# A change to a kernel

A Trainium2 kernel in raw Bass. Each change is traced through the code before it is run; then its result is given, and at the end why.

## The inputs

From the reference program:

~~~python
D_MODEL = 2048
BATCH = 1
SEQ = 256
DEPTH = 1
GRID_W = 64
NA_HEAD_DIM = 64
NA_WIDTH = D_MODEL // 2
NA_HEADS = NA_WIDTH // NA_HEAD_DIM
NA_WIN_ROWS = 8
NA_WIN_COLS = 16
HG_KEY_DIM = 128
HG_VAL_DIM = 128
HG_WIDTH = D_MODEL // 2
HG_HEADS = HG_WIDTH // HG_VAL_DIM
HG_KEY_WIDTH = HG_HEADS * HG_KEY_DIM
HG_CHUNK = 64
N_BRANCHES = 2
NORM_EPS = 1e-6
IN_COLS = 4 * NA_WIDTH + 3 * HG_KEY_WIDTH + 2 * HG_WIDTH + N_BRANCHES * D_MODEL
kernel_name = "hybrid_natten_hgrn2_gated_merge_encoder"
_drawn_inputs = setup_inputs
def setup_inputs(seed: int = 0) -> dict:
    key = jax.random.key(seed)
    ks = jax.random.split(key, 11)
    f32 = jnp.float32
    nrm = lambda k, s: jax.random.normal(k, s, f32)
    x = nrm(ks[0], (BATCH, SEQ, D_MODEL))
    norm_pre_w = 1.0 + 0.02 * nrm(ks[1], (DEPTH, D_MODEL))
    w_in = nrm(ks[2], (DEPTH, D_MODEL, IN_COLS)) * D_MODEL ** -0.5
    b_gate = 0.02 * nrm(ks[3], (DEPTH, N_BRANCHES * D_MODEL))
    na_rel_bias = 0.1 * nrm(ks[4], (DEPTH, NA_HEADS, 2 * NA_WIN_ROWS - 1, 2 * NA_WIN_COLS - 1))
    hg_lb_logits = 0.5 * nrm(ks[5], (DEPTH + 1, 2, HG_KEY_WIDTH))
    hg_norm_w = 1.0 + 0.02 * nrm(ks[6], (DEPTH, HG_WIDTH))
    w_branch = nrm(ks[7], (DEPTH, NA_WIDTH + HG_WIDTH, D_MODEL)) * NA_WIDTH ** -0.5
    w_out = nrm(ks[8], (DEPTH, D_MODEL, D_MODEL)) * D_MODEL ** -0.5
    norm_post_w = 1.0 + 0.02 * nrm(ks[9], (DEPTH, D_MODEL))
    return {"x": x, "norm_pre_w": norm_pre_w, "w_in": w_in, "b_gate": b_gate,
            "na_rel_bias": na_rel_bias, "hg_lb_logits": hg_lb_logits, "hg_norm_w": hg_norm_w,
            "w_branch": w_branch, "w_out": w_out, "norm_post_w": norm_post_w}
def setup_inputs(seed=0):
    import zlib
    import numpy as np
    out = dict(_drawn_inputs(seed))
    spreads = {}
    factors = {'b_gate': 8.0, 'na_rel_bias': 12.269, 'hg_norm_w': 11.446, 'norm_post_w': 11.275}
    for name, (base, spread) in spreads.items():
        noise = np.random.default_rng([zlib.crc32(name.encode()), seed]).standard_normal(out[name].shape)
        drawn = base * np.exp(spread * noise) if base else spread * noise
        out[name] = __import__('jax').numpy.asarray(drawn.astype(out[name].dtype))
    for name, factor in factors.items():
        out[name] = (out[name] * factor).astype(out[name].dtype)
    return out
~~~

## The kernel

This version passes the check below. Parts that the changes do not touch are left out, as marked.

~~~python
from contextlib import ExitStack
import concourse.bass as bass
from concourse import mybir
ALU = mybir.AluOpType
ACT = mybir.ActivationFunctionType
AX = mybir.AxisListType
F32 = mybir.dt.float32
F32R = mybir.dt.float32r
U32 = mybir.dt.uint32
P = 128
T = 256
D = 2048
KT = D // P
NG = 8
# ... lines 15 to 22 left out
EPS = 1e-6
NEG = -1e30
IN_SLOTS = 10
TAIL_GATES = (24, 25, 27, 28, 29, 30, 26, 31)
I_SLOTS = (30, 31)
TAIL = len(TAIL_GATES)
PRE_BLOCKS = 4
N_PRE = 4 * PRE_BLOCKS
M_IN = NG * IN_SLOTS + TAIL
N_IN = N_PRE + M_IN
N_BR = D // P
LAST_BLOCK = 3
RAW = 4
# ... lines 36 to 38 left out
EARLY_LEVELS, LATE_LEVELS = (0, 1, 2), (3, 4, 5, 6)
# ... lines 40 to 57 left out
    def settle(self, engine, but=0):
# ... lines 59 to 61 left out
def encoder_layer(nc, x, norm_pre_w, w_in, b_gate, band_bias, hg_lb_logits, hg_norm_w, w_branch,
                  w_out, norm_post_w, out):
# ... lines 64 to 66 left out
    with ExitStack() as ctx:
# ... lines 68 to 72 left out
        branch_hl = sb("branch_hl", [P, 2 * NG, 2 * T], F32R)
# ... lines 74 to 78 left out
        x_tok = big[:, 0:16, :].rearrange("p (t a) c -> p t (a c)", t=2)
        o_tok = big[:, 16:32, :].rearrange("p (t a) c -> p t (a c)", t=2)
# ... lines 81 to 109 left out
        ssq = small2[:, 32:40]
        ssum, msq, rstd = small2[:, 40:42], small2[:, 42:44], small2[:, 44:46]
# ... lines 112 to 115 left out
        post_w = wide[:, :, :].rearrange("p a b -> p (a b)")
        psum = ctx.enter_context(nc.psum_tensor("psum", [P, 8, 512], F32))
        bank = [psum[:, i, :] for i in range(8)]
        ps_scores = psum[:, 0:2, 0:2 * BAND]
        ps_o, ps_tr = bank[2:4]
        ps_proj, ps_lvl = bank[4:6], bank[6:8]
# ... lines 122 to 128 left out
        turn_bank = (None, *bank[1:4], bank[7], bank[0], bank[6], bank[1])
        first_turned = (bank[0], bank[6])
        ps_norm, ps_vec = bank[4][:, 0:KT], bank[7][:, 0:72]
# ... lines 132 to 142 left out
        half_used = sem("half_used")
        part_ready = sem("part_ready")
        tile_out = sem("tile_out")
# ... lines 146 to 164 left out
        pv_done, nz_tanh = sem("pv_done"), sem("nz_tanh")
# ... lines 166 to 168 left out
        dec_ready, lvl_done, lvl_taken = sem("dec_ready"), sem("lvl_done"), sem("lvl_taken")
# ... lines 170 to 176 left out
        tail_landed, block_sq, out_taken = sem("tail_landed"), sem("block_sq"), sem("out_taken")
        fin_step, msq2_ready, rstd2_ready = sem("fin_step"), sem("msq2_ready"), sem("rstd2_ready")
# ... lines 179 to 184 left out
        def grid_rows(ap, t):
            return ap[0].rearrange("(r u c) d -> u c r d", r=ROWS, u=2)[t]
        def store(engine, t, c):
            engine.dma_start(grid_rows(out, t)[:, :, c * 512:(c + 1) * 512],
                             o_tok[:, t, c * 512:(c + 1) * 512]).then_inc(out_stored, 16)
# ... lines 190 to 197 left out
            return n, n % RAW, raw_count(n // RAW, n % RAW)
        def token_tiles(home, c, t):
            first = big[:, 12 * c + home, t * P:(t + 1) * P]
            return bass.AP(first.tensor, first.offset, [list(first.ap[0]), [3 * T, 4], [1, P]])
        def by_columns(ap):
            return ap.rearrange("p (c r) -> p r c", r=ROWS)
        def by_rows(ap):
            return ap.rearrange("p (r c) -> p r c", r=ROWS)
        def turned_square(r, j):
            before, behind = r == 0 and j == 0, r == 2 and j == 3
            u0, halves = (1, 1) if before else (0, 1 if behind else 2)
            key_square = (j + r - 1) % 4
            src = prob[SQ * j:SQ * (j + 1), 0:SQ]
            src = bass.AP(src.tensor, src.offset + u0 * BAND + r * SQ,
                          [list(src.ap[0]), [2 * BAND, 2], [BAND, halves], [1, SQ]])
            kt, column = (0, 4) if before else (1, 0) if behind else (0, j)
# ... lines 214 to 219 stand in the diff
            return ap[:, bass.ds(i, 1)].rearrange("p a b -> p (a b)")
        def block_columns(ap, c):
            return ap[:, 512 * c:512 * (c + 1)] if isinstance(c, int) else ap[:, bass.ds(c * 512, 512)]
        def column(ap, i):
            return ap[:, i:i + 1] if isinstance(i, int) else ap[:, bass.ds(i, 1)]
        def both_tiles(ap):
            return bass.AP(ap.tensor, ap.offset, [list(ap.ap[0]), [3 * P, 2], [1, P]])
        blk = ctx.enter_context(nc.Block())
        @blk.sync
        def _(sp):
            def load(r, src, n):
                wait(sp, lo_ready, n * 2 - 2 * RAW + 2)
                dst = raw[:, r, :]
                k = src.shape[1]
                sp.dma_start(dst.rearrange("p (k c) -> p k c", k=k), src).then_inc(raw_landed[r], 16)
            def load_bias(g):
# ... lines 236 to 256 left out
            def load_x(first_k, last_k, t, landed):
                cols = slice(first_k * P, last_k * P)
                sp.dma_start(x_tok[:, t, cols], grid_rows(x, t)[:, :, cols]).then_inc(landed, 16)
            def early(n):
# ... lines 261 to 280 left out
            early(2)
            for t in range(2):
                sp.wait_ge(x_landed[1][t], 16)
            for n in range(3, N_PRE):
                early(n)
            for g in range(NG):
                group(g)
            for t in range(TAIL):
                col = GATE_TILE + TAIL_GATES[t]
                n, r, _ = place(NG, t)
                load(r, w_in_v[:, :, col * P:col * P + P], n)
            for jj in range(0, N_BR // RAW):
                for r in range(RAW):
                    load(r, w_branch_v[:, :, bass.ds(jj * (RAW * P) + r * P, P)], jj * RAW + (N_IN + r))
            for c in range(0, 4):
                for r in range(4):
                    load(r, w_out_v[:, 4 * r:4 * r + 4, bass.ds(c * 512, 512)], c * RAW + (N_IN + N_BR + r))
# ... lines 298 to 302 left out
        def _(pool):
# ... lines 304 to 322 left out
            nc.gpsimd.tensor_tensor(rstd, msq, neg_half.to_broadcast([P, 2]), ALU.pow).then_inc(rstd_ready, 1)
# ... lines 324 to 327 left out
                nc.gpsimd.memset(hg[:, 2:4, :], 1.0).then_inc(ones_set, 1)
            def power(g):
                pool.wait_ge(ms_ready, g + 1)
                nc.gpsimd.tensor_tensor(hg_rst, hg_ms, neg_half.to_broadcast([P, 2]), ALU.pow).then_inc(rst_ready, 1)
            set_ones(0)
            for g in range(1, NG):
                set_ones(g)
                power(g - 1)
            power(NG - 1)
            def out_power(t):
                pool.wait_ge(msq2_ready, t + 1)
                nc.gpsimd.tensor_tensor(rstd[:, t:t + 1], msq[:, t:t + 1], neg_half, ALU.pow).then_inc(rstd2_ready, 1)
            def add_scaled(i):
                t, c = SHARED_BLOCKS[i]
                pool.wait_ge(scaled, i + 1)
                v = block_columns(o_tok[:, t, :], c)
# ... lines 344 to 351 stand in the diff
            def split_hi(n, r, landed, h):
                if isinstance(n, int) and n == 1:
                    for k in range(2):
                        act.wait_ge(first_landed[FIRST_K + 2 * h + k], 16)
                elif h == 0:
                    act.wait_ge(raw_landed[r], landed)
                wait(act, half_used, n * 2 + h - HALVES + 1)
                nc.scalar.activation(w_hi[:, (2 * r + h) % HALVES, :], raw[:, r, 1024 * h:1024 * (h + 1)],
                                     ACT.Copy).then_inc(hi_ready, 1)
            def split_tile(n, r, landed):
                split_hi(n, r, landed, 0)
                split_hi(n, r, landed, 1)
            def split_next(n, n4, r):
                r1, c1 = (r + 1) % RAW, n4 + (r + 1) // RAW
                split_tile(n + 1, r1, raw_count(c1, r1))
            def take_part(n, b):
                act.wait_ge(half_used, n * 2 + 2)
                nc.scalar.activation(part[:, b, :], ps_proj[b][:, T:2 * T], ACT.Copy).then_inc(part_ready, 1)
            def gate_tanh(i, g, s):
                act.wait_ge(tile_out, made(g, s))
                v = at(gates, i)
                nc.scalar.activation(v, v, ACT.Tanh, scale=0.5, bias=column(half_bg, i)).then_inc(gate_ready, 1)
            def tanh_half(v, g, s, semaphore):
                act.wait_ge(tile_out, made(g, s))
                nc.scalar.activation(v[0], v[1], ACT.Tanh, scale=0.5).then_inc(semaphore, 1)
            def exp_heads(g):
                act.wait_ge(max_ready, g + 1)
                for i in range(4):
                    v = prob[:, i * BAND:(i + 1) * BAND]
                    nc.scalar.activation(v, v, ACT.Exp, bias=nmax[:, i:i + 1],
                                         accum_out=rsum[:, i:i + 1]).then_inc(exp_ready, 1)
# ... lines 383 to 395 left out
                    gate_tanh(g * 3 + 2, g, NSLOT_G2)
            def out_square(g):
                act.wait_ge(hg_out, g + 1)
                for i in range(2):
                    nc.scalar.activation(o_sq[:, i * P:(i + 1) * P], ps_tr[:, i * P:(i + 1) * P], ACT.Square,
                                         accum_out=hg_ss[:, i:i + 1]).then_inc(ss_done, 1)
            def out_scale(g):
                act.wait_ge(rst_ready, g + 1)
                for i in range(2):
                    nc.scalar.activation(o_h[:, i * P:(i + 1) * P], ps_tr[:, i * P:(i + 1) * P], ACT.Copy,
                                         scale=hg_rst[:, i:i + 1]).then_inc(o_scaled, 1)
            def hgrn_hi(g):
                act.wait_ge(ob_ready, g + 1)
                nc.scalar.activation(at(branch_hl, g + NG)[:, 0:T], o_h, ACT.Copy).then_inc(ob_hi, 1)
            def previous(g, s):
                if s == 0:
# ... lines 412 to 420 stand in the diff
            def group(g, first):
                for s in range(IN_SLOTS):
                    split_tile(*place(g, s + 1))
                    if first and s == 0:
                        take_block(PRE_BLOCKS - 1)
                    if not first:
                        previous(g, s)
                    attention(g, s)
                    take_part(place(g, s)[0], s % 2)
            def first_split_hi(k):
                act.wait_ge(first_landed[k], 16)
                nc.scalar.activation(w_hi[:, k // 2, 512 * (k % 2):512 * (k % 2) + 512],
                                     raw[:, 0, 512 * k:512 * (k + 1)],
                                     ACT.Copy).then_inc(hi_ready if k % 2 else first_w_hi, 1)
            def first_hi(t):
                act.wait_ge(xt_done, t + 1)
                for k in range(2):
                    nc.scalar.activation(x_hl[:, k, t * P:(t + 1) * P], first_turned[t][:, k * P:(k + 1) * P], ACT.Copy,
                                         scale=norm_w[:, k:k + 1]).then_inc(xhi_ready, 1)
            def x_hi(k):
                act.wait_ge(xt_done, k // 2 + 2)
                nc.scalar.activation(x_hl[:, k, 0:T], turn_bank[k // 2][:, (k % 2) * T:(k % 2 + 1) * T], ACT.Copy,
                                     scale=norm_w[:, k:k + 1]).then_inc(xhi_ready, 1)
            def square(side):
                wait(act, ss_ready, 2 * side)
                for t in range(2):
# ... lines 447 to 449 left out
                    nc.scalar.activation(squares[t], x_tok[:, t, side * (D // 2):(side + 1) * (D // 2)], ACT.Square,
                                         accum_out=ssq[:, 2 * side + t:2 * side + t + 1]).then_inc(ss_ready, 1)
            def take_block(c):
                act.wait_ge(half_used, 8 * (c + 1))
                if c == 0:
                    act.wait_ge(rstd_ready, 1)
                for t in range(2):
                    src = bank[4 + 2 * (c % 2) + t].rearrange("p (g c) -> p g c", g=4)
                    nc.scalar.activation(token_tiles(V_HOME if c < 2 else I_HOME, c % 2, t), src, ACT.Copy,
                                         scale=rstd[:, t:t + 1]).then_inc(block_taken, 1)
            def act_hi(i):
                act.wait_ge(xs_ready, i + 1)
                nc.scalar.activation(act_hl[:, 2 * i:2 * i + 2, 0:T], x_pair[i % 2], ACT.Copy).then_inc(act_hi_ready, 1)
# ... lines 463 to 469 left out
            nc.scalar.activation(norm_w, ps_norm, ACT.Copy).then_inc(norm_ready, 1)
# ... lines 471 to 483 left out
            nc.scalar.activation(vec[:, 0:72], ps_vec, ACT.Copy).then_inc(vec_ready, 1)
# ... lines 485 to 492 left out
            for n in range(2, N_PRE):
                split_tile(*early_place(n + 1))
                if n % 4 == 0:
                    take_block(n // 4 - 1)
                if n == 5:
                    act.wait_ge(lbm_ready, 1)
                    nc.scalar.activation(lb0, lb0, ACT.Exp)
                    nc.scalar.activation(lb1, lb1, ACT.Exp).then_inc(lbe_ready, 1)
                if 7 <= n < 15:
                    act_hi(n - 7)
            for g in range(NG):
                group(g, g == 0)
            for t in range(TAIL):
                split_tile(*place(NG, t + 1))
                if t > 0:
# ... lines 508 to 515 stand in the diff
                nc.scalar.activation(part[:, 0, :], ps_proj[b][:, T:2 * T], ACT.Copy).then_inc(part_ready, 1)
                act.wait_ge(half_used, n * 2 + 2)
                nc.scalar.activation(part[:, 1, :], ps_lvl[b][:, T:2 * T], ACT.Copy).then_inc(part_ready, 1)
            def split_y(j, b):
# ... lines 520 to 530 stand in the diff
            for jj in range(1, N_BR // RAW):
                for r in range(RAW):
                    n = jj * RAW + (N_IN + r)
                    split_next(n, jj + N_IN // RAW, r)
# ... lines 535 to 549 stand in the diff
            for r in range(RAW - 1):
                split_next(LAST_BLOCK * RAW + N_IN + N_BR + r, LAST_BLOCK + (N_IN + N_BR) // RAW, r)
# ... lines 552 to 565 stand in the diff
                store(act, t, c)
        @blk.vector
        def _(dve):
            take_s = Steps(take_step, LEVELS - 2)
            na_s, hg_s, ob_s = Steps(na_step, 3), Steps(hg_step, 2 * 2 + 1 + 2 * (LEVELS - 1)), Steps(ob_step, 1)
            def split_lo(n, r, h):
                dve.wait_ge(hi_ready, n * 2 + h + 1)
                i = (2 * r + h) % HALVES
                nc.vector.tensor_tensor(w_lo[:, i, :], raw[:, r, 1024 * h:1024 * (h + 1)],
                                        w_hi[:, i, :].bitcast(F32), ALU.subtract).then_inc(lo_ready, 1)
            def split_tile(n, r):
                split_lo(n, r, 0)
                split_lo(n, r, 1)
            def split_next(n, r):
                split_tile(n + 1, (r + 1) % RAW)
            def take_tile(g, s, dst):
# ... lines 582 to 584 left out
                if dst is f_in or dst is suf_b or dst is hq:
                    dst, src, prt = by_rows(dst), by_columns(src), by_columns(prt)
                nc.vector.tensor_tensor(dst, src, prt, ALU.add).then_inc(tile_out, 1)
            def scores_and_max(g, near):
                dve.wait_ge(s_done, g + 1)
                if near:
                    take_s.resume(g - 1)
                    dve.wait_ge(lvl_taken, g * 3 - 2)
                dve.wait_ge(bias_landed, (g + 1) * 16)
                nc.vector.scalar_tensor_tensor(out=prob.rearrange("p (a k) -> p a k", a=2), in0=ps_scores,
                                               scalar=HEAD ** -0.5, in1=bias[:, :, :],
                                               op0=ALU.mult, op1=ALU.add).then_inc(s_taken, 1)
# ... lines 597 to 600 left out
                nc.vector.tensor_reduce(nmax, prob.rearrange("p (i k) -> p i k", i=4), AX.X, ALU.max,
# ... lines 602 to 604 left out
            def normalise(g, near):
# ... lines 606 to 615 left out
                na_s.done(nc.vector.tensor_tensor(v, v, each, ALU.mult))
# ... lines 617 to 626 left out
            def gate_constants(v, keep, key, semaphore, g, direction):
                dve.wait_ge(semaphore, g + 1)
                i = g + 8 * direction
                hg_s.done(nc.vector.tensor_scalar(key, v, column(half_shut, i), column(half_open, i),
                                                  ALU.mult, ALU.add))
                hg_s.done(nc.vector.tensor_scalar(keep, v, column(half_open, i), column(mid, i), ALU.mult, ALU.add))
            def sides(left, right, half, left_at=0, right_at=None, spread=1):
                start = left.offset + left_at
                step = right.offset + (half if right_at is None else right_at) - start
                return bass.AP(left.tensor, start, [list(left.ap[0]), [2 * half, T // (2 * half)], [step, 2], [spread, half]])
            def grow(half, taken=None):
                if taken is not None:
                    take_s.settle(dve)
                hg_s.done(nc.vector.tensor_tensor(sides(suf_f, pre_b, half), sides(suf_f, pre_b, half),
                                                  sides(pre_f, suf_b, half, 2 * half - 1, 0, 0), ALU.mult))
                if taken is not None:
                    take_near(taken)
                hg_s.settle(dve)
                hg_s.done(nc.vector.tensor_tensor(sides(suf_b, pre_f, half), sides(suf_b, pre_f, half),
                                                  sides(suf_b, pre_f, half, half, half - 1, 0), ALU.mult))
            def decayed(g, level, taken=None):
# ... lines 648 to 654 left out
                nc.vector.tensor_tensor(sides(q_out, q_out, half), sides(hq, hq, half), sides(suf_b, pre_f, half), ALU.mult)
                nc.vector.tensor_tensor(sides(k_out, k_out, half), sides(key_f, key_b, half),
                                        sides(suf_f, pre_b, half), ALU.mult).then_inc(dec_ready, 1)
# ... lines 658 to 662 left out
            def take_near(level):
# ... lines 664 to 670 left out
                if level == last:
                    ins.then_inc(lvl_taken, 1)
                else:
                    take_s.done(ins)
            def last_near():
                dve.wait_ge(lvl_done, NG * 3 - 1)
                dve.wait_ge(lvl_taken, NG * 3 - 2)
# ... lines 678 to 683 left out
            def take_far(g):
                dve.wait_ge(lvl_done, g * 3 + 3)
                nc.vector.tensor_copy(scores_t[:, P:3 * P], ps_tr[:, 0:T]).then_inc(lvl_taken, 1)
            def attention(g, s, first=False):
# ... lines 688 to 699 left out
                if s == 6:
# ... lines 701 to 704 left out
                    hg_s.done(nc.vector.tensor_tensor(key_s, key_f, key_b, ALU.add))
                    dve.wait_ge(tile_out, made(g, NSLOT_HQ))
# ... lines 707 to 712 left out
                if s == 9:
# ... lines 714 to 716 left out
                    na_s.done(nc.vector.scalar_tensor_tensor(out=na_th, in0=na_th, scalar=1.0, in1=na_z,
                                                             op0=ALU.add, op1=ALU.mult))
                    take_near(0)
                    dve.wait_ge(pv_done, g + 1)
                    take_s.settle(dve)
                    na_s.settle(dve)
                    nc.vector.scalar_tensor_tensor(out=na_th, in0=na_th, scalar=0.5, in1=ps_o[:, 0:T], op0=ALU.mult,
                                                   op1=ALU.mult).then_inc(oa_ready, 1)
# ... lines 725 to 729 left out
            def mean_square(g):
                dve.wait_ge(ss_done, g * 2 + 2)
                nc.vector.tensor_scalar(hg_ms, hg_ss, 1.0 / P, EPS, ALU.mult, ALU.add).then_inc(ms_ready, 1)
            def hgrn_out(g):
                ob_s.begin(g)
                dve.wait_ge(hz_tanh, g + 1)
                ob_s.done(nc.vector.scalar_tensor_tensor(out=hth, in0=hth, scalar=1.0, in1=hz, op0=ALU.add,
                                                         op1=ALU.mult))
                ob_s.settle(dve)
                ob_s.end()
                dve.wait_ge(o_turned, g + 1)
                nc.vector.scalar_tensor_tensor(out=o_h, in0=ps_tr[:, T:2 * T], scalar=column(half_hgw, g), in1=hth,
                                               op0=ALU.mult, op1=ALU.mult).then_inc(ob_ready, 1)
            def hgrn_lo(g):
                dve.wait_ge(ob_hi, g + 1)
                nc.vector.tensor_tensor(at(branch_hl, g + NG)[:, T:2 * T], o_h,
                                        at(branch_hl, g + NG)[:, 0:T].bitcast(F32), ALU.subtract).then_inc(ob_lo, 1)
            def previous(g, s):
                if s == 0:
                    hg_s.resume(g - 1)
                    take_s.resume(g - 1)
                    decayed(g - 1, 3, 2)
                    decayed(g - 1, 4)
                if s == 1:
                    decayed(g - 1, 5)
                    decayed(g - 1, 6)
                    attention_lo(g - 1)
                if s == 2:
                    decayed(g - 1, 7)
                    hg_s.end()
                if s == 8:
                    hgrn_out(g - 1)
                if s == 9:
                    hgrn_lo(g - 1)
# ... lines 764 to 769 left out
            def gate_set_up():
# ... lines 771 to 774 left out
                nc.vector.tensor_scalar(half_bg, vec[:, 32:64], 0.5, None, ALU.mult)
                nc.vector.tensor_scalar(half_hgw, vec[:, 64:72], 0.5, None, ALU.mult).then_inc(vec_ready, 1)
                dve.wait_ge(lbe_ready, 1)
                link(nc.vector.tensor_tensor(lb_r, lb0, lb1, ALU.add))
                link(nc.vector.reciprocal(lb_r, lb_r))
                link(nc.vector.tensor_tensor(lb0, lb0, lb_r, ALU.mult))
                link(nc.vector.tensor_tensor(lb1, lb1, lb_r, ALU.mult))
                link(nc.vector.tensor_scalar(half_open, lb1, 0.5, None, ALU.mult))
                nc.vector.tensor_scalar(half_shut, lb1, -0.5, None, ALU.mult)
                link(nc.vector.tensor_tensor(mid, lb0, half_open, ALU.add))
            def level_masks():
                dve.wait_ge(const_step, 2 + 14)
                for level in range(1, 7):
# ... lines 788 to 790 left out
                    else:
                        ins = nc.vector.tensor_scalar(same, same, -1.0, 1.0, ALU.mult, ALU.add)
# ... lines 793 to 795 left out
            def group(g, first):
                for s in range(IN_SLOTS):
                    split_tile(*place(g, s + 1)[0:2])
                    if not first:
                        previous(g, s)
# ... lines 801 to 804 left out
            def first_lo(t):
                dve.wait_ge(xhi_ready, 2 * t + 2)
                for k in range(2):
                    nc.vector.scalar_tensor_tensor(out=x_hl[:, k, T + t * P:T + (t + 1) * P],
# ... lines 809 to 811 left out
                                                   op0=ALU.mult, op1=ALU.subtract).then_inc(xn_ready, 1)
            def x_lo(k):
                dve.wait_ge(xhi_ready, k - k % 2 + 4)
                nc.vector.scalar_tensor_tensor(out=x_hl[:, k, T:2 * T],
                                               in0=turn_bank[k // 2][:, (k % 2) * T:(k % 2 + 1) * T],
                                               scalar=norm_w[:, k:k + 1], in1=x_hl[:, k, 0:T].bitcast(F32),
                                               op0=ALU.mult, op1=ALU.subtract).then_inc(xn_ready, 1)
            def rstd_set_up():
                dve.wait_ge(ss_ready, 4)
                link(nc.vector.tensor_tensor(ssum, ssq[:, 0:2], ssq[:, 2:4], ALU.add))
                nc.vector.tensor_scalar(msq, ssum, 1.0 / D, EPS, ALU.mult, ALU.add).then_inc(msq_ready, 1)
            def make_turner():
                dve.wait_ge(rstd_ready, 1)
                dve.wait_ge(const_step, 5)
                for t in range(2):
                    nc.vector.tensor_scalar(turner[:, t, :], block[:, 0, :], rstd[:, t:t + 1], None,
                                            ALU.mult).then_inc(turner_ready, 1)
            def scale_pair(i):
# ... lines 830 to 832 left out
                nc.vector.tensor_tensor(v, x_hl[:, 2 * i:2 * i + 2, 0:T].bitcast(F32),
                                        x_hl[:, 2 * i:2 * i + 2, T:2 * T].bitcast(F32), ALU.add).then_inc(xs_step, 1)
                dve.wait_ge(xs_step, i + 1)
                nc.vector.tensor_tensor(v, v, rows, ALU.mult).then_inc(xs_ready, 1)
# ... lines 837 to 866 left out
                    rstd_set_up()
                if n == 3:
                    level_masks()
                if n == 4:
                    make_turner()
                if n == 5:
                    gate_set_up()
                    dve.wait_ge(rows_ready, 1)
                if 7 <= n < 15:
                    act_lo(n - 7)
                if 6 <= n < 14:
                    scale_pair(n - 6)
            for g in range(NG):
                group(g, g == 0)
            for t in range(TAIL):
                split_tile(*place(NG, t + 1)[0:2])
# ... lines 883 to 894 stand in the diff
                ya, yb = hz, hth
                for i, (y, ps) in enumerate(((ya, ps_proj[b]), (yb, ps_lvl[b]))):
                    dve.wait_ge(part_ready, j * 2 + (M_IN + i + 1))
                    nc.vector.tensor_tensor(y, ps[:, 0:T], part[:, i, :], ALU.add).then_inc(y_step, 1)
                for i, y in enumerate((ya, yb)):
                    dve.wait_ge(y_step, j * 4 + i + 1)
                    nc.vector.scalar_tensor_tensor(out=y, in0=at(gates, j + N_BR * i), scalar=1.0, in1=y,
                                                   op0=ALU.add, op1=ALU.mult).then_inc(y_step, 1)
                dve.wait_ge(y_step, j * 4 + 4)
                nc.vector.tensor_tensor(y_sums[b], ya, yb, ALU.add).then_inc(y_sum, 1)
            def split_y(j, b):
                dve.wait_ge(y_hi, j + 1)
                nc.vector.scalar_tensor_tensor(out=at(act_hl, j)[:, T:2 * T], in0=y_sums[b], scalar=0.5,
                                               in1=at(act_hl, j)[:, 0:T].bitcast(F32), op0=ALU.mult,
                                               op1=ALU.subtract).then_inc(y_ready, 1)
            for r in range(RAW):
                split_next(N_IN + r, r)
# ... lines 912 to 914 left out
            for jj in range(1, N_BR // RAW):
                for r in range(RAW):
                    split_next(jj * RAW + (N_IN + r), r)
                    split_y(jj * RAW + (r - 1), (r - 1) % 2)
                    merge(r % 2, jj * RAW + r)
            split_y(N_BR - 1, 1)
            def weigh(c, t):
                dve.wait_ge(block_sq, c * 2 + t + 1)
                nc.vector.tensor_tensor(at(psum, c * 2 + t), at(psum, c * 2 + t),
                                        block_columns(post_w, c), ALU.mult).then_inc(out_taken, 1)
            for c in range(0, LAST_BLOCK):
                for r in range(RAW):
                    split_next(c * RAW + (N_IN + N_BR + r), r)
                dve.wait_ge(tail_landed, 3 * 16)
                for t in range(2):
# ... lines 930 to 954 stand in the diff
                    dve.wait_ge(out_taken, 8)
                add_residual(1, c)
        @blk.tensor
        def _(pe):
            def project(n, r, sums, operand, between):
                def half(h):
                    return (2 * r + h) % HALVES, [(8 * h + kk, slice(kk * P, (kk + 1) * P)) for kk in range(8)]
                whole = sums[0] is sums[1]
                for h in range(2):
                    pe.wait_ge(hi_ready, n * 2 + h + 1)
                    if h == 1 and not whole:
                        between()
                    i, blocks = half(h)
                    for k, w in blocks:
                        nc.tensor.matmul(sums[h][:, :], w_hi[:, i, w], operand[:, k, :], start=k == 0 if whole else k % 8 == 0,
# ... lines 970 to 972 left out
                for h in range(2):
# ... lines 974 to 978 left out
                    ins.then_inc(half_used, 1)
# ... lines 980 to 984 left out
            def turn_x(first_k, last_k, t, landed):
                pe.wait_ge(landed, 16)
                for k in range(first_k, last_k):
                    ins = nc.tensor.transpose(turned(k, t), x_tok[:, t, k * P:(k + 1) * P], block[:, 0, :])
# ... lines 989 to 993 left out
            def first_products(k, t):
# ... lines 995 to 998 left out
                nc.tensor.matmul(bank[4 + t], hi, w_hi[:, k // 2, w], start=(k == 0), stop=False)
                nc.tensor.matmul(bank[4 + t], lo, w_hi[:, k // 2, w], start=False, stop=False)
                pe.wait_ge(lo_ready if k % 2 else first_w_lo, k // 2 + 1)
                return nc.tensor.matmul(bank[4 + t], hi, w_lo[:, k // 2, w], start=False, stop=False)
            def first_tile():
# ... lines 1004 to 1009 left out
                ins.then_inc(half_used, 1)
# ... lines 1011 to 1015 left out
                ins.then_inc(half_used, 1)
            def early_tile(n):
                c, r = n // 4, n % 4
                for h in range(2):
# ... lines 1020 to 1031 left out
                    elif c > 1 and r == 0 and h == 0:
# ... lines 1033 to 1035 left out
                    for t in range(2):
                        sums = bank[4 + 2 * (c % 2) + t]
# ... lines 1038 to 1044 left out
                    ins.then_inc(half_used, 1)
            def both_scores(g):
                pe.wait_ge(tile_out, made(g, NSLOT_K))
# ... lines 1048 to 1058 left out
            def heads_out(g):
# ... lines 1060 to 1071 left out
                ins.then_inc(pv_done, 1)
# ... lines 1073 to 1082 left out
            def near_session(g, levels):
                early = levels is EARLY_LEVELS
                pe.wait_ge(dec_ready, g * 8 + levels[-1] + 1)
                if early:
                    wait(pe, lvl_taken, g * 3 - 1)
                    near_scores(near_slot[0], key_s, hq, 0)
                else:
                    pe.wait_ge(lvl_taken, g * 3 + 1)
                for i, level in enumerate(levels):
                    q, k = dec_of(level)
                    ins = near_scores(near_slot[i + early], k, q, level)
# ... lines 1094 to 1103 left out
            def hgrn_sum(g):
                pe.wait_ge(lvl_taken, g * 3 + 3)
# ... lines 1106 to 1113 left out
                ins.then_inc(hg_out, 1)
            def turn_out(g):
                pe.wait_ge(o_scaled, g * 2 + 2)
                for i in range(2):
                    c = slice(i * P, (i + 1) * P)
                    ins = nc.tensor.matmul(by_columns(ps_tr[:, T:2 * T])[:, 2 * i:2 * i + 2, :], o_h[:, c],
                                           block[:, 0, :].rearrange("p (r c) -> p r c", r=2), start=True, stop=True,
                                           is_transpose=True)
                ins.then_inc(o_turned, 1)
            def attention(g, s):
                if s == 2:
                    both_scores(g)
                if s == 8:
                    heads_out(g)
                    near_session(g, EARLY_LEVELS)
            def previous(g, s):
# ... lines 1130 to 1138 stand in the diff
                    n, r, _ = place(g, s)
                    wait(pe, tile_out, made(g, s - 2))
                    def between():
                        if s == 0:
                            if not first:
                                attention(g - 1, IN_SLOTS - 1)
                        else:
                            attention(g, s - 1)
                            if not first:
                                previous(g, s - 1)
                    project(n, r, [ps_proj[s % 2]] * 2, act_hl, between)
            pe.wait_ge(const_step, 1)
            warm(WARM_UP)
            pe.wait_ge(const_step, 4)
            pe.wait_ge(norm_landed, 16)
            nc.tensor.transpose(ps_norm, norm_rows[:, :], block[0:KT, 0, 0:KT]).then_inc(norm_turned, 1)
            warm(1)
            first_tile()
            pe.wait_ge(vec_landed, 3 * 16)
            nc.tensor.transpose(ps_vec, vec_rows[:, :], block[0:72, 0, 0:72]).then_inc(vec_turned, 1)
            for n in range(1, N_PRE):
                early_tile(n)
            pe.wait_ge(act_ready, KT // 2)
            pe.wait_ge(block_taken, 2 * (PRE_BLOCKS - 1))
            for g in range(NG):
                group(g, g == 0)
            for t in range(TAIL):
                n, r, _ = place(NG, t)
# ... lines 1167 to 1173 stand in the diff
                else:
                    pe.wait_ge(y_sum, j - 1)
                project(n, r, [ps_proj[r % 2], ps_lvl[r % 2]], branch_hl, lambda: pe.wait_ge(ob_lo, NG))
            pe.wait_ge(oa_lo, NG)
            for r in range(RAW):
                branch(N_IN + r, r, r)
            for jj in range(1, N_BR // RAW):
                for r in range(RAW):
                    branch(jj * RAW + (N_IN + r), r, jj * RAW + r)
            def out_sums(c, t, r, h):
                for kk in range(2):
                    k = 4 * r + 2 * h + kk
                    w, i = slice(kk * 512, (kk + 1) * 512), (2 * r + h) % HALVES
                    hi, lo = act_hl[:, k, t * P:(t + 1) * P], act_hl[:, k, T + t * P:T + (t + 1) * P]
                    o = at(psum, c * 2 + t)
                    nc.tensor.matmul(o, hi, w_hi[:, i, w], start=(k == 0), stop=False)
                    nc.tensor.matmul(o, hi, w_lo[:, i, w], start=False, stop=False)
                    ins = nc.tensor.matmul(o, lo, w_hi[:, i, w], start=False, stop=(k == KT - 1))
                return ins
            def column_block(c):
                for r in range(RAW):
# ... lines 1195 to 1211 stand in the diff
    k = q // SQ * SQ - SQ + np.arange(BAND)
    q_col, q_row, k_col, k_row = q // ROWS, q % ROWS, k // ROWS, k % ROWS
    first = np.clip(q_col - WIN_C // 2, 0, GRID_W - WIN_C)
    seen = (k_col >= first) & (k_col < first + WIN_C)
    value = rel_bias[0][:, k_row - q_row + 7, np.where(seen, k_col - q_col + WIN_C - 1, 0)]
    return np.where(seen, value, np.float32(NEG)).reshape(NG, 2, P, 2 * BAND).transpose(0, 2, 1, 3).reshape(NG, P, 4 * BAND)
_INS = ["x", "norm_pre_w", "w_in", "b_gate", "band_bias", "hg_lb_logits", "hg_norm_w", "w_branch", "w_out",
        "norm_post_w"]
def kernel(**inputs):
    import numpy as _np
    import concourse.bacc as _bacc
    from concourse.bass_utils import run_bass_kernel_spmd as _run
    inputs["band_bias"] = banded(inputs.pop("na_rel_bias"))
    nc = _bacc.Bacc("TRN2", target_bir_lowering=False, num_devices=1)
    arrays, args = {}, []
    for name in _INS:
# ... lines 1228 to 1230 left out
    out = nc.dram_tensor("out_0", (1, T, D), F32, kind="ExternalOutput").ap()
# ... lines 1232 to 1234 left out
~~~

## The check

Each version is built for the chip and then run in the instruction-level simulator with its race detector on. The run must end, and the outputs must be finite and agree with the reference within bounds. A version can fail by a data race, a semaphore race, a deadlock, NaN or inf, wrong values, a read of memory that it has not written, or a refusal by the build. The simulator fills memory that was never written with NaN and refuses most reads of bytes that still belong to an earlier tile. The race detector takes semaphore waits and drains, with what follows from them, as order. Queue order serves between TensorE's matmuls and transposes, except in the row-tile case below; on another engine it does not order a compute instruction's write after an earlier compute instruction's read, whatever the distance. It also counts as data races, when nothing orders them, two engines on one PSUM bank and 32-partition quadrant, reads included; two matmuls from different row tiles of one tiling mode into one bank and quadrant; and two Pool instructions in which different Q7 cores both read or both write the same 16 partitions, the cores being counted from each operand's start partition. A wait on an engine's compute instruction covers its earlier compute instructions. Most reads of SBUF or PSUM bytes last written under another tensor's name are refused, padding included.

## Change 1, to the kernel above

~~~diff
--- before.py
+++ after.py
@@ -214,6 +214,10 @@
             dst = prob_t[SQ * key_square:SQ * (key_square + 1), 0, kt, SQ * column:SQ * (column + 1)]
             dst = bass.AP(dst.tensor, dst.offset, [list(dst.ap[0]), [2 * SEEN, 2], [SEEN + SQ, halves], [1, SQ]])
             return dst, src
+        def block_used(c, t):
+            if c == LAST_BLOCK:
+                return 2 * (N_IN + N_BR + RAW * LAST_BLOCK + RAW // 2) + t + 1
+            return 2 * (N_IN + N_BR + RAW * (c + 1))
         def at(ap, i):
             if isinstance(i, int):
                 return ap[:, i]
@@ -344,8 +348,8 @@
                 nc.gpsimd.tensor_tensor(v, v, block_columns(x_tok[:, t, :], c), ALU.add).then_inc(pool_out_ready, 1)
             out_power(0)
             add_scaled(0)
+            add_scaled(1)
             out_power(1)
-            add_scaled(1)
             add_scaled(2)
         @blk.scalar
         def _(act):
@@ -412,9 +416,9 @@
                     tanh_half((hth, hz), g - 1, NSLOT_HZ, hz_tanh)
                     act.wait_ge(oa_ready, g)
                     nc.scalar.activation(at(branch_hl, g - 1)[:, 0:T], na_th, ACT.Copy).then_inc(oa_hi, 1)
-                if s == 6:
+                if s == (5 if g == NG else 6):
                     out_square(g - 1)
-                if s == 7:
+                if s == (6 if g == NG else 7):
                     out_scale(g - 1)
                 if s == 9:
                     hgrn_hi(g - 1)
@@ -508,8 +512,8 @@
                     gate_tanh(TAIL_GATES[t - 1], NG, t - 1)
                 previous(NG, t)
                 take_part(place(NG, t)[0], t % 2)
+            hgrn_hi(NG - 1)
             gate_tanh(TAIL_GATES[-1], NG, TAIL - 1)
-            hgrn_hi(NG - 1)
             def take_branch(n, b, j):
                 act.wait_ge(half_used, n * 2 + 1)
                 wait(act, y_sum, j)
@@ -520,11 +524,12 @@
                 act.wait_ge(y_sum, j + 1)
                 nc.scalar.activation(at(act_hl, j)[:, 0:T], y_sums[b], ACT.Copy,
                                      scale=0.5).then_inc(y_hi, 1)
-            act.wait_ge(tile_out, M_IN)
-            act.wait_ge(pv_done, NG)
-            act.dma_start(post_w, norm_post_w.partition_broadcast(P)).then_inc(tail_landed, 16)
             for r in range(RAW):
                 split_next(N_IN + r, N_IN // RAW, r)
+                if r == 1:
+                    act.wait_ge(pv_done, NG)
+                    act.wait_ge(lvl_taken, 3 * NG)
+                    act.dma_start(post_w, norm_post_w.partition_broadcast(P)).then_inc(tail_landed, 16)
                 if r:
                     split_y(r - 1, (r - 1) % 2)
                 take_branch(N_IN + r, r % 2, r)
@@ -535,15 +540,16 @@
                     split_y(jj * RAW + (r - 1), (r - 1) % 2)
                     take_branch(n, r % 2, jj * RAW + r)
             split_y(N_BR - 1, 1)
-            for t in range(2):
-                act.dma_start(x_tok[:, t, :], grid_rows(x, t)).then_inc(tail_landed, 16)
-            def block_square(c, t, early=0):
-                act.wait_ge(half_used, c * (2 * RAW) + (2 * (N_IN + N_BR + RAW) - early))
+            def block_square(c, t):
+                act.wait_ge(half_used, block_used(c, t))
                 nc.scalar.activation(hg[:, 2 * t:2 * t + 2, :].rearrange("p a b -> p (a b)"), at(psum, c * 2 + t),
-                                     ACT.Square, accum_out=column(ssq, c + 4 * t)).then_inc(block_sq, 1)
+                                     ACT.Square, scale=D ** -0.5,
+                                     accum_out=column(ssq, c + 4 * t)).then_inc(block_sq, 1)
             for c in range(0, LAST_BLOCK):
                 for r in range(RAW):
                     split_next(c * RAW + (N_IN + N_BR + r), c + (N_IN + N_BR) // RAW, r)
+                    if c == 0 and 0 < r < 3:
+                        act.dma_start(x_tok[:, r - 1, :], grid_rows(x, r - 1)).then_inc(tail_landed, 16)
                 for t in range(2):
                     block_square(c, t)
                 act.wait_ge(block_sq, c * 2 + 2)
@@ -552,14 +558,14 @@
             def scale(i):
                 t, c = SHARED_BLOCKS[i]
                 act.wait_ge(rstd2_ready, t + 1)
-                nc.scalar.activation(block_columns(o_tok[:, t, :], c), bank[c * 2 + t], ACT.Copy,
+                v = block_columns(o_tok[:, t, :], c)
+                nc.scalar.activation(v, v if c == LAST_BLOCK else bank[c * 2 + t], ACT.Copy,
                                      scale=rstd[:, t:t + 1]).then_inc(scaled, 1)
-            block_square(LAST_BLOCK, 0, early=1)
-            act.wait_ge(out_taken, 6)
+            block_square(LAST_BLOCK, 0)
+            act.wait_ge(out_taken, 7)
             scale(0)
+            scale(1)
             block_square(LAST_BLOCK, 1)
-            act.wait_ge(out_taken, 7)
-            scale(1)
             scale(2)
             for i, (t, c) in enumerate(SHARED_BLOCKS):
                 act.wait_ge(pool_out_ready, i + 1)
@@ -883,12 +889,12 @@
                 previous(NG, t)
                 if t == 3:
                     last_near()
-                if t == 4:
                     take_far(NG - 1)
-                if t == 6:
+                if t == 5:
                     mean_square(NG - 1)
+                if t == 7:
+                    hgrn_out(NG - 1)
                 take_tile(NG, t, gates[:, TAIL_GATES[t], :])
-            hgrn_out(NG - 1)
             hgrn_lo(NG - 1)
             dve.wait_ge(gate_ready, 4 * NG)
             def merge(b, j):
@@ -930,25 +936,33 @@
                     weigh(c, t)
             for r in range(RAW - 1):
                 split_next(LAST_BLOCK * RAW + N_IN + N_BR + r, r)
+            def weigh_last(t):
+                dve.wait_ge(half_used, block_used(LAST_BLOCK, t))
+                nc.vector.tensor_tensor(block_columns(o_tok[:, t, :], LAST_BLOCK), bank[2 * LAST_BLOCK + t],
+                                        block_columns(post_w, LAST_BLOCK), ALU.mult).then_inc(out_taken, 1)
             def out_mean_square(t):
                 dve.wait_ge(block_sq, 2 * LAST_BLOCK + t + 1)
-                nc.vector.tensor_reduce(ssum[:, t:t + 1], ssq[:, 4 * t:4 * t + 4], AX.X, ALU.add).then_inc(fin_step, 1)
-                dve.wait_ge(fin_step, t + 1)
-                nc.vector.tensor_scalar(msq[:, t:t + 1], ssum[:, t:t + 1], 1.0 / D, EPS, ALU.mult,
+                nc.vector.tensor_tensor(msq[:, t:t + 1], ssum[:, t:t + 1], ssq[:, 4 * t + 3:4 * t + 4],
                                         ALU.add).then_inc(msq2_ready, 1)
             def add_residual(t, c):
-                nc.vector.scalar_tensor_tensor(out=block_columns(o_tok[:, t, :], c), in0=bank[c * 2 + t],
+                v = block_columns(o_tok[:, t, :], c)
+                nc.vector.scalar_tensor_tensor(out=v, in0=v if c == LAST_BLOCK else bank[c * 2 + t],
                                                scalar=rstd[:, t:t + 1],
                                                in1=block_columns(x_tok[:, t, :], c), op0=ALU.mult,
                                                op1=ALU.add).then_inc(out_ready, 1)
+            for t in range(2):
+                nc.vector.tensor_reduce(msq[:, t:t + 1], ssq[:, 4 * t:4 * t + 3], AX.X, ALU.add).then_inc(fin_step, 1)
+            dve.wait_ge(fin_step, 2)
+            nc.vector.tensor_scalar(ssum, msq, EPS, None, ALU.add).then_inc(fin_step, 1)
+            weigh_last(0)
+            dve.wait_ge(fin_step, 3)
             out_mean_square(0)
-            weigh(LAST_BLOCK, 0)
             dve.wait_ge(rstd2_ready, 1)
             dve.wait_ge(out_taken, 6)
             for c in (0, 1):
                 add_residual(0, c)
+            weigh_last(1)
             out_mean_square(1)
-            weigh(LAST_BLOCK, 1)
             dve.wait_ge(rstd2_ready, 2)
             for c in (0, 1, 3):
                 if c == 3:
@@ -1130,9 +1144,9 @@
                 if s == 2:
                     near_session(g - 1, LATE_LEVELS)
                     far_scores(g - 1)
-                if s == 5:
+                if s == (4 if g == NG else 5):
                     hgrn_sum(g - 1)
-                if s == 7:
+                if s == (6 if g == NG else 7):
                     turn_out(g - 1)
             def group(g, first):
                 for s in range(IN_SLOTS):
@@ -1167,7 +1181,6 @@
                 pe.wait_ge(tile_out, made(NG, t - 2))
                 project(n, r, [ps_proj[t % 2]] * 2, act_hl,
                         lambda: previous(NG, t - 1) if t else attention(NG - 1, IN_SLOTS - 1))
-            previous(NG, TAIL - 1)
             def branch(n, r, j):
                 if isinstance(j, int) and j < 2:
                     pe.wait_ge(tile_out, M_IN - 1 + j)
@@ -1195,17 +1208,20 @@
                     for h in range(2):
                         pe.wait_ge(lo_ready, c * (2 * RAW) + (2 * (N_IN + N_BR + r) + h + 1))
                         pe.wait_ge(y_ready, 4 * r + 2 * h + 2)
-                        if not (c is LAST_BLOCK and r == RAW - 1):
+                        if not (c is LAST_BLOCK and r >= RAW // 2):
                             for t in range(2):
                                 ins = out_sums(c, t, r, h)
                             ins.then_inc(half_used, 1)
+                        elif c is LAST_BLOCK:
+                            ins = out_sums(c, 0, r, h)
+                return ins
             for c in range(0, LAST_BLOCK):
                 column_block(c)
-            column_block(LAST_BLOCK)
-            for t in range(2):
+            column_block(LAST_BLOCK).then_inc(half_used, 1)
+            for r in range(RAW // 2, RAW):
                 for h in range(2):
-                    ins = out_sums(LAST_BLOCK, t, RAW - 1, h)
-                ins.then_inc(half_used, 1)
+                    ins = out_sums(LAST_BLOCK, 1, r, h)
+            ins.then_inc(half_used, 1)
 def banded(rel_bias):
     import numpy as np
     q = np.arange(T).reshape(2, P).T[:, :, None]
~~~

### Trace

1. The diff in order.
   - `block_used(c, t)` gives targets on `half_used`.
   - Pool: `add_scaled(1)` now precedes `out_power(1)`.
   - ACT `previous`: for g == NG, `out_square` runs at s 5 and `out_scale` at s 6. `hgrn_hi(NG - 1)` precedes the last `gate_tanh`.
   - ACT: the `post_w` load moves to r == 1 of the first branch loop, behind `pv_done` and `lvl_taken`. The `x_tok` loads move into c == 0.
   - ACT: `block_square` gains a scale and new targets. `scale(i)` reads `o_tok` for block 3, and `scale(1)` precedes `block_square(3, 1)`.
   - DVE tail: `take_far` at t 3, `mean_square` at t 5, `hgrn_out` at t 7.
   - DVE end: `weigh_last` goes from PSUM to `o_tok`. The mean square is split into partial sums in `msq` and `ssum`.
   - PE: `hgrn_sum` at s 4, `turn_out` at s 6, and the trailing `previous` call removed. In the last block t = 1 is deferred for r = 2, 3.

2. Does `half_used` reach the new targets? Let B = 2*(N_IN + N_BR + 12), the count after three output blocks. In block 3, r = 0, 1 with h = 0, 1 gives four increments, to B+4. For r = 2, 3 only `out_sums(c, 0, r, h)` runs, with no increment inside. `column_block(LAST_BLOCK).then_inc` makes B+5 and the deferred t = 1 group makes B+6. `block_used(3, 0)` = B+4+0+1 = B+5, and for t = 1 it is B+6. For c = 0, `block_used` is 2*(N_IN+N_BR+4), the eighth increment of that block. Counts agree.

3. Could the final splits starve or overwrite weights? `split_hi` waits for n*2+h-HALVES+1. For r = 3, h = 1 this is B+8-HALVES. The value of HALVES is left out. With 4 slots the target is B+4, which is reached before r = 2 is multiplied. With 8 slots it is lower still. With 4 slots, r = 2 holds slots 0, 1 and r = 3 holds 2, 3. No split follows, so the deferred t = 1 matmuls still find their data. Its bank 7 was started at k = 0 and is then only accumulated into.

4. Does the tail dependency chain close?
   - PE runs `previous(NG, 2)` inside tile 3, so `far_scores` raises `lvl_done` to 24 before DVE's `take_far` at t = 3 needs it.
   - PE tile 5 runs `hgrn_sum` at s 4, needing `lvl_taken` 24, given by that `take_far`.
   - ACT at t = 5 waits `hg_out` 8, then DVE's `mean_square` at t = 5 waits `ss_done` 16.
   - Pool's power follows, then ACT's `out_scale` at t = 6.
   - PE tile 7 runs `turn_out` from `previous(NG, 6)`, and DVE's `hgrn_out` at t = 7 waits `o_turned` 8.
   
   Each producer is ahead of its waiter. The removed trailing `previous(NG, 7)` has no action left to perform, since the last one is s 6.

5. Does the earlier `hgrn_out` clash on bank 3 or `o_h`? Its PSUM read follows `wait_ge(o_turned, g + 1)`, which follows PE's wait for `o_scaled` 16, so ACT's reads of `ps_tr` are complete. PE's transposes reading `o_h` are complete too. `hgrn_lo` waits `ob_hi`, supplied by the moved `hgrn_hi`.

6. Are the moved loads behind the old users? The `x_tok` loads come after `split_y(N_BR - 1, 1)`, which waited `y_sum` 16, past the last `merge`. DVE's `tail_landed` 48 is met: one `post_w` load plus two `x_tok` loads, all issued before ACT's first `block_square`. The full layout of `wide`, behind `post_w`, is left out. The printed waits for `pv_done` 8 and `lvl_taken` 24 cover the last attention output and the last score copies, and ACT already waited `hg_out` 8. No failure can be shown there.

7. Is the new mean-square arithmetic consistent? `Square` with `scale=D ** -0.5` sums x²/D. The reduce takes blocks 0..2, `ssum` adds EPS, and `out_mean_square` adds block 3's sum. That equals the old total/D + EPS. The reduce is behind `block_sq` 6, waited by `weigh(2, 1)`. `fin_step` 2 guards `msq` to `ssum`, and `fin_step` 3 guards `ssum` and the overwrite of `msq`. Values stay right.

8. Does the Pool reorder block? `SHARED_BLOCKS` is left out. DVE adds (0,0), (0,1), (1,0), (1,1), (1,3), leaving (0,2), (0,3), (1,2) for Pool. In that order the first two are t = 0 and need only `rstd2_ready` 1, which fits `scale(1)` preceding `block_square(3, 1)`. ACT's `out_taken` target of 7 before `scale(0)` is met by `weigh_last(0)` after the six ordinary weighs, without needing `rstd`. No cycle.

9. Who touches bank 6 after B+5? ACT: `block_square(LAST_BLOCK, 0)` does `act.wait_ge(half_used, block_used(c, t))` and reads `at(psum, 6)`. DVE: `weigh_last(0)` does `dve.wait_ge(half_used, block_used(LAST_BLOCK, t))` and reads `bank[2 * LAST_BLOCK + t]`, which is also bank 6, on all 128 partitions. Before the change, `weigh(LAST_BLOCK, 0)` waited `block_sq` 7, placing the DVE access after ACT's square. Does another wait replace it? DVE's latest `block_sq` wait ahead of `weigh_last(0)` is 6, from `weigh(2, 1)`. `fin_step` 2 and 3 are DVE's own. The wait for `block_sq` 7 is in `out_mean_square(0)`, after the read. In the other direction, ACT waits `out_taken` 7 only after issuing `block_square(3, 0)`. Neither engine has an edge to the other.

10. Does reading only make the overlap harmless? The Trainium skill's page on PSUM (Partial Sum Buffer) says two engines on one bank and quadrant collide even when both only read, ScalarE with VectorE included, and that the readers mostly get wrong data. The check counts it as a data race as well.

11. Is the t = 1 pair the same? `weigh_last(1)` and `block_square(3, 1)` both wait B+6 and both read bank 7. DVE's prior `rstd2_ready` 1 concerns t = 0 and `out_taken` 6 the six ordinary weighs, and `scale(0)` and `scale(1)` give no order against the square. The same unordered pair appears again. `block_square(3, 0)` against PE's deferred matmuls is separate: bank 6 against bank 7.

12. Forecast: the counts, tail chain and arithmetic hold on the printed lines. The first fault met is the DVE and ACT reads of bank 6, released by one `half_used` value with nothing between them. It is present on every schedule as a missing order, and bank 7 repeats it. The race detector should report a data race of the PSUM bank kind.

Verdict before the run: it fails with a data race (chance of passing: 4 in 100).

### Result

The version failed with a data race.

~~~text
PsumBankConflict: PSUM bank conflict (core 0): Activation READ(psum) and the earlier DVE READ(psum) both use PSUM bank 6, partitions 0-31, and nothing orders them: the earlier instruction is DVE instruction #1072 and engine Activation is only synchronized with DVE instructions through #1068.
Prior Instruction I-3934 : DVE TensorTensor wait:S[half_used]>=269 out=[dt.float32@big_set+5632:[[8192, 128], [1, 512]]] in=[dt.float32@psum_set+3072:[[4096, 128], [1, 512]], dt.float32@wide_set+1536:[[2048, 128], [1, 512]]] op=AluOpType.mult  update:S[out_taken]++1
Current Instruction I-1836 : ACT Activation wait:S[half_used]>=269 out=[dt.float32@hg_set:[[3328, 128], [1, 512]], dt.float32@small2_set+35:[[64, 128], [1, 1]]] in=[dt.float32@psum_set+3072:[[4096, 128], [1, 512]], 0, 0.02209708691207961, 0] func=ActivationFunctionType.Square  update:S[block_sq]++1
~~~

## Trying a fix

Step 9 found this fault: the DVE read is `weigh_last(0)`, the Activation read `block_square(LAST_BLOCK, 0)`, both released by `half_used` 269 onto bank 6. Step 11 found the bank 7 twin. Making `weigh_last` wait for its square's `block_sq` orders both pairs and keeps the square first.

~~~diff
--- before.py
+++ after.py
@@ -938,5 +938,5 @@
                 split_next(LAST_BLOCK * RAW + N_IN + N_BR + r, r)
             def weigh_last(t):
-                dve.wait_ge(half_used, block_used(LAST_BLOCK, t))
+                dve.wait_ge(block_sq, 2 * LAST_BLOCK + t + 1)
                 nc.vector.tensor_tensor(block_columns(o_tok[:, t, :], LAST_BLOCK), bank[2 * LAST_BLOCK + t],
                                         block_columns(post_w, LAST_BLOCK), ALU.mult).then_inc(out_taken, 1)
~~~

`block_sq` 7 and 8 follow the squares, which themselves waited for PE's final sums, so the `half_used` order is inherited. ACT issues its first square before waiting for `out_taken` 7, and the second needs only `rstd2_ready` 1 through the scales, so no cycle appears. The remaining risk is a later fault in the in-place `o_tok` scaling, or the left-out order of `SHARED_BLOCKS`. Chance of passing: 90 in 100.

The patched version passed the check.

The run confirms the patched order on banks 6 and 7 in the simulator; the patched version was not run on a chip. The patch cures the fault and gives up the overlap of each weighing with its square. The forecast's "needs only `rstd2_ready` 1" is false: the second square also follows ACT's `out_taken` 7 wait and waits for `half_used` 270. The `SHARED_BLOCKS` order stays a guess at a left-out line.

## Why change 1 failed

The deciding rule is in the check's text and in the Trainium skill's page on PSUM (Partial Sum Buffer): two engines on one bank and quadrant collide, reads against reads included. Before the change, the wait for the square's `block_sq` in `weigh(LAST_BLOCK, t)` kept the two reads apart. On a chip, overlapping reads raise `PSUM_COLLISION` and mostly return wrong data, so a chip would be harmed too wherever the two reads overlap (not run).

The trace in hindsight. The forecast before the first run was right, and step 9 decided it, with step 10 supplying the rule for two reads. Step 2's count holds: 2 * (104 + 16 + 12) = 264, and 264 + 5 gives the target of both engines.

Step 11's second pair, both waiting for 270, was not reported in the failing run, which stopped at the first. The patched version does not have it, since `weigh_last(1)` now waits `block_sq` 8. Step 3 (the value of HALVES), step 6 (the layout of `wide`) and step 8 (`SHARED_BLOCKS`) rested on left-out lines. The patched version keeps those parts unchanged, so its pass supports them in the simulator only.

To carry over. When a change moves a PSUM read from a wait on another engine's completion to a wait on the matmul that fills the bank, list every engine released by that same value. Two readers on different engines need an order between themselves too when they read one bank and quadrant.
